# A change to a kernel

A Trainium2 kernel in raw Bass. Each change is traced through the code before it is run; then its result is given, and at the end why.

## The inputs

From the reference program:

~~~python
D_MODEL = 1024
BATCH = 1
SEQ = 512
DEPTH = 1
CHUNK = 64
D_CONV = 1024
CONV_WIDTH = 3
HEAD_DIM = 64
N_HEADS = 16
D_ATT = N_HEADS * HEAD_DIM
Q_BLOCK = 128
N_GROUPS = 4
EXPERTS_PER_GROUP = 8
N_EXPERTS = N_GROUPS * EXPERTS_PER_GROUP
TOP_K = 2
D_EXPERT = 512
MOE_BLOCK = 256
EPS = 1e-6
SPLITS = (D_CONV, D_CONV, D_CONV, D_ATT, D_ATT, D_ATT, N_HEADS, D_MODEL, D_MODEL)
D_IN_PROJ = sum(SPLITS)
DEPTH_2 = 2
RMS_EPS = 1e-6
M_HEADS = 4
M_HEAD_DIM = D_MODEL // 4
M_WIDTH = M_HEADS * M_HEAD_DIM
CONV_K = 4
P_GROUPS = 4
P_WINDOWS = (2, 4, 8, 16)
P_GROUP_DIM = D_MODEL // 4
P_WIDTH = P_GROUPS * P_GROUP_DIM
A_IN = 3 * M_WIDTH + 2 * M_HEADS + 2 * P_WIDTH
A_OUT_IN = M_WIDTH + P_WIDTH
C_HEADS = 8
QK_NOPE = 128
QK_ROPE = 64
QK_HEAD = QK_NOPE + QK_ROPE
V_HEAD = 128
Q_LORA = 384
KV_LORA = 256
C_WIDTH = C_HEADS * V_HEAD
C_IN = Q_LORA + KV_LORA + QK_ROPE + C_WIDTH
ROPE_THETA = 10000.0
N_A = (DEPTH_2 + 1) // 2
N_C = DEPTH_2 // 2
_drawn_inputs = setup_inputs
def setup_inputs(seed=0):
    out = dict(first_inputs(seed))
    for name, value in second_inputs(seed + 1).items():
        if name != "x":
            out[name + "_2"] = value
    return out
def setup_inputs(seed=0):
    import zlib
    import numpy as np
    out = dict(_drawn_inputs(seed))
    spreads = {}
    factors = {'conv_b': 3.604,
     'a_norm_g_2': 2.745,
     'a_conv_b_2': 4.515,
     'a_head_norm_g_2': 7.774,
     'a_skip_2': 8.0,
     'c_norm_g_2': 8.0,
     'c_q_norm_g_2': 8.0,
     'c_kv_norm_g_2': 8.0,
     'c_qn_g_2': 8.0,
     'c_kn_g_2': 8.0}
    for name, (base, spread) in spreads.items():
        noise = np.random.default_rng([zlib.crc32(name.encode()), seed]).standard_normal(out[name].shape)
        drawn = base * np.exp(spread * noise) if base else spread * noise
        out[name] = __import__('jax').numpy.asarray(drawn.astype(out[name].dtype))
    for name, factor in factors.items():
        out[name] = (out[name] * factor).astype(out[name].dtype)
    return out
~~~

## The kernel

This version passes the check below. Parts that the changes do not touch are left out, as marked.

~~~python
from contextlib import ExitStack
import numpy as np
import concourse.bass as bass
from concourse import mybir
F32 = mybir.dt.float32
F32R = mybir.dt.float32r
BF16 = mybir.dt.bfloat16
I32 = mybir.dt.int32
ALU = mybir.AluOpType
ACT = mybir.ActivationFunctionType
AX_X = mybir.AxisListType.X
P = 128
SEQ = 512
D = 1024
TT = SEQ // P
# ... lines 16 to 23 left out
CAP = 64
SPLIT_KC = KC - 1
TOPK = 2
OVF = SEQ * TOPK // CAP - 1
# ... lines 28 to 41 left out
BASE = 16512
SLICE = 8192
RINGS = 3
BIG = 16384
# ... lines 46 to 62 left out
def constants():
# ... lines 64 to 73 left out
    rows = np.arange(TOPK)[:, None] * SEQ + np.arange(TT)[None, :] * P
    c[:, C_ROW:C_SPARE] = rows.reshape(-1)[None, :] + r[:, None] + 1
    c[:, C_SPARE] = TOPK * SEQ + r + 1
# ... lines 77 to 85 left out
    n, steps, before = H1 * TT, [], ("qk", 0)
    after = {("qk", j): ("qk", j + 1) if j == 6 else ("gatt", j // 2) if j % 2 else ("v1", (j + 1) // 2) for j in range(1, 7)}
# ... lines 88 to 197 left out
def build_kernel(nc, t):
    with ExitStack() as ctx:
        def at(name, shape, dt, offset):
            return nc.alloc_sbuf_tensor_at(name, shape, dt, offset=offset)
        def big(name, i, dt=F32, shape=(P, KC, SEQ), extra=0):
            return at(name, list(shape), dt, A0 + i * BIG + extra)
        sems = {}
        def sem(name):
            if name not in sems:
                sems[name] = ctx.enter_context(nc.semaphore(name))
            return sems[name]
# ... lines 209 to 238 left out
        tok_w = misc("tok_w", [P, 2, TT], F32)
# ... lines 240 to 242 left out
        over = misc("over", [P, 32], I32)
# ... lines 244 to 261 left out
        q_both, q_high, k_high, k_low = (
            [[big(f"{name}{b}{x}", 2 + b, F32R, (P, SEQ), 2048 * (2 * n + x)) for x in range(2)] for b in range(2)]
# ... lines 264 to 292 left out
        xg = at("xg", [2 * CAP, D], F32, BASE + 2 * BIG)
        ys = [at(f"ys{p}", [CAP, D], F32, BASE + 2 * BIG + 8192 + 4096 * p) for p in range(2)]
# ... lines 295 to 316 left out
        hot = temp("hot", 4, (P, TOPK, TT, NG, EPG))
        hots = temp("hots", 5, (P, TT, NG, EPG), BF16)
        novf, incl, first, ones_e = (temp(n, 5, (P, NE), extra=512 + 128 * i) for i, n in enumerate(("novf", "incl", "first", "ones_e")))
        hot_block = temp("hot_block", 6, (P, TOPK * TT, NBLK))
        hot_slot = temp("hot_slot", 7, (P, TOPK * TT, CAP))
# ... lines 322 to 325 left out
        starts_e = temp("starts_e", 9, (P, TOPK * TT, NE))
# ... lines 327 to 360 left out
        cT_hi = big("cT_hi", 2, F32R, (P, 5, SEQ))
        cT_lo = big("cT_lo", 3, F32R, (P, 5, SEQ))
        qb = at("qb", [P, TT, 2, QKH], F32, A0 + 2 * BIG + 10240)
        kb = at("kb", [P, TT, 2, NOPE], F32, A0 + 3 * BIG + 10240)
        qnT, knT = big("qnT", 4, shape=(P, CH, SEQ)), big("knT", 6, shape=(P, CH, SEQ))
        qpT = big("qpT", 7, shape=(P, CH // 2, SEQ))
        kpT = big("kpT", 7, shape=(P, CH // 2, SEQ), extra=8192)
# ... lines 368 to 385 left out
        p3_t = [big(f"p3_t{b}", 2, shape=(P, SEQ), extra=2048 * b) for b in range(4)]
        rope_q, rope_k, rope_k_lo = ([temp(f"{name}0", n, dt=F32R), big(f"{name}1", 3, F32R, (P, SEQ), 2048 * m)]
# ... lines 388 to 390 left out
        x3_dram = nc.dram_tensor("x3_dram", (SEQ, D), F32).ap()
        h2_dram = nc.dram_tensor("h2_dram", (SEQ, D), F32).ap()
        y_dram = nc.dram_tensor("y_dram", (TOPK * SEQ + CAP, D), F32).ap()
# ... lines 394 to 477 left out
        order = outputs_in_order()
# ... lines 479 to 515 left out
        dve_step, act_step, pool_step = sem("dve_step"), sem("act_step"), sem("pool_step")
# ... lines 517 to 523 left out
        gathered = sem("gathered")
        scattered = sem("scattered")
# ... lines 526 to 549 left out
        def _(sp):
# ... lines 551 to 589 left out
                    sp.wait_ge(sem("gain_row_made"), 16)
                    sp.dma_start(g_ffn[:, :], gain_dram.rearrange("d o -> o d").to_broadcast([P, D])).then_inc(sem("g_ffn_loaded"), 16)
                load_slice(n)
            sp.dma_start(w_router[:, :, :], t["w_router"]).then_inc(router_loaded, 16)
            until_taken(sp, ("att_out", KC - 1))
            load_expert(0, 0)
            sp.wait_ge(results, order[("mix_out", 1, TT - 1)] + 1)
            sp.dma_start(ring_down[1][:, :, :], down_src(1)).then_inc(down_landed[1], 16)
            for tt in range(TT):
                sp.wait_ge(sem("h2_rows"), tt + 1)
                sp.dma_start(h2_dram[tt * P:(tt + 1) * P, :], h2g[:, tt, :]).then_inc(h2_stored, 16)
            sp.wait_ge(results, order[("logits", 0)] + 1)
            sp.dma_start(ring_up[1][:, :, :], up_src(1)).then_inc(up_landed[1], 16)
            sp.wait_ge(h2_stored, 16 * TT)
            sp.dma_start(ring_gate[1][:, :, :], gate_src(1)).then_inc(gate_landed[1], 16)
            sp.wait_ge(sem("over_made"), 1)
            sp.dma_start(gfin[:, :], t["norm_final_g"].unsqueeze(0).to_broadcast([P, D])).then_inc(gfin_loaded, 16)
            next_gate((None, 0), 0)
            next_up((None, 0), 0)
            with sp.Fori(0, NE // 2 - 2) as i:
                for k in range(2):
                    e, p = (i, 1 + k), (1 + k) % 2
                    next_gate(e, p)
                    next_up(e, p)
                    next_down(expert(e, -1), 1 - p)
            next_gate((None, NE - 3), 1)
            next_up((None, NE - 3), 1)
            next_down((None, NE - 4), 0)
            sp.wait_ge(gate_done, NE - 1)
            sp.dma_start(down_last[:, :, :], down_src(NE - 1)).then_inc(sem("last_down_landed"), 16)
            sp.wait_ge(up_done, NE)
            load_slice(slices1)
            load_slice(slices1 + 1)
            sp.wait_ge(down_done, NE - 1)
            load_slice(slices1 + 2)
            count, expert_of = over_values(sp)
            with sp.If(count > 0):
                with sp.Fori(0, OVF) as i:
                    with sp.If(count > i):
                        sp.wait_ge(sem("ovf_free"), i + 1)
                        e = expert_of(i)
                        sp.dma_start(ring_gate[0][:, :, :], gate_src(e)).then_inc(sem("ovf_gate"), 16)
                        sp.dma_start(ring_up[0][:, :, :], up_src(e)).then_inc(sem("ovf_up"), 16)
                        sp.dma_start(ring_down[0][:, :, :], down_src(e)).then_inc(sem("ovf_down"), 16)
            sp.wait_ge(moe_done, 1)
            y_v = y_dram[0:TOPK * SEQ, :].rearrange("(k t p) d -> k p t d", k=TOPK, p=P)
            for tt in range(TT):
                sp.dma_start(y1_tok[:, tt, :], y_v[0, :, tt, :]).then_inc(sem(f"y_loaded{tt}"), 16)
                sp.dma_start(y2_tok[:, tt, :], y_v[1, :, tt, :]).then_inc(sem(f"y_loaded{tt}"), 16)
            for tt in range(TT):
                sp.wait_ge(sem("x3_made"), tt + 1)
                sp.dma_start(x3_dram[tt * P:(tt + 1) * P, :], x1_tok[:, tt, :]).then_inc(x3_stored, 16)
            first3 = slice_no[("w_out2", 0, 0)]
            for n in range(slices1 + RINGS, n_slices):
                load_slice(n)
                if n == first3:
                    until_taken(sp, ("zp", KC - 1))
                    sp.wait_ge(x3_stored, 16 * TT)
                    sp.dma_start(x4_tok[:, :, :], tok_view(x3_dram)).then_inc(sem("x3_back"), 16)
                    for k, g in enumerate(("c_qn_rope_g", "c_kn_rope_g")):
                        sp.dma_start(gr[:, k, :], t[g].unsqueeze(0).to_broadcast([P, ROPE])).then_inc(sem("gr_loaded"), 16)
            for s in range(4):
                for tt in (2 * (s % 2), 2 * (s % 2) + 1):
                    until_taken(sp, ("out3", s // 2, tt))
                sp.dma_start(out_v[:, 2 * (s % 2):2 * (s % 2) + 2, 512 * (s // 2):512 * (s // 2) + 512],
                             x4_tok[:, 2 * (s % 2):2 * (s % 2) + 2, 512 * (s // 2):512 * (s // 2) + 512]).then_inc(sem("stored"), 16)
            sp.wait_ge(sem("stored"), 64)
        @block.gpsimd
        def _(pool):
            steps = [0]
            def step(ins):
                steps[0] += 1
                ins.then_inc(pool_step, 1)
                pool.wait_ge(pool_step, steps[0])
            pool.wait_ge(sem("neg_made"), 1)
            for j in range(KC):
                pool.wait_ge(sem("qk_hi"), 2 * j + 1)
                for x in range(2):
                    own, other, h = half_rows(x), half_rows(1 - x), 2 * j + x
                    nc.gpsimd.tensor_copy(q_high[j % 2][x][own, :], q_both[j % 2][x][own, :]).then_inc(sem("q_high_made"), 1)
# ... lines 670 to 681 stand in the diff
                pool.indirect_dma_start(out=xg[:, :], out_offset=None, in_=h2_dram,
                                        in_offset=bass.IndirectOffsetOnAxis(ap=get_row[:, :], axis=0),
                                        bounds_check=SEQ - 1, oob_is_err=False).then_inc(gathered, 16)
            def scatter(p):
                pool.indirect_dma_start(out=y_dram, out_offset=bass.IndirectOffsetOnAxis(ap=put_row[p][:, :], axis=0),
                                        in_=ys[p][:, :], in_offset=None,
                                        bounds_check=TOPK * SEQ - 1, oob_is_err=False).then_inc(scattered, 16)
            def get_pair(e):
                for x in range(2):
                    nc.gpsimd.tensor_copy(get_row[half_rows(x), :], table[:, bass.ds(each(expert(e, x), 1), 1), 0])\
                        .then_inc(sem("get_ready"), 1)
                pool.wait_ge(sem("get_ready"), each(e, 1, 2))
                pool.sem_inc(turn, 1)
                gather()
            def put(e, p):
                pool.wait_ge(y_made, each(e, 1, 1))
                pool.sem_inc(turn, 1)
                pool.wait_ge(scattered, each(e, 16, 32))
                pool.sem_inc(turn, 1)
                nc.gpsimd.tensor_copy(put_row[p][:, :], table[:, bass.ds(each(e, 1), 1), 1]).then_inc(sem("put_ready"), 1)
                pool.wait_ge(sem("put_ready"), each(e, 1, 1))
                pool.sem_inc(turn, 1)
                scatter(p)
            pool.wait_ge(sem("get_ready"), 2)
            pool.sem_inc(turn, 1)
            gather()
            pool.wait_ge(sem("table_made"), 1)
            pool.wait_ge(x_turned, 1)
            get_pair((None, 2))
            with pool.Fori(0, NE // 2 - 1) as i:
                pool.wait_ge(x_turned, i + 2)
                pool.sem_inc(turn, 1)
                get_pair((i, 4))
                for k in range(2):
                    put((i, k), k)
            put((None, NE - 2), 0)
            pool.wait_ge(scattered, 16 * NE)
            pool.sem_inc(turn, 1)
            nc.gpsimd.tensor_copy(put_row[1][:, :], table[:, NE - 1:NE, 1]).then_inc(sem("put_ready"), 1)
            pool.wait_ge(sem("put_ready"), NE)
            count, _ = over_values(pool)
            pool.wait_ge(y_made, NE)
            pool.sem_inc(turn, 1)
            scatter(1)
            pool.wait_ge(gathered, 16 * (NE // 2 + 1))
            pool.wait_ge(scattered, 16 * (NE + 2))
            nc.gpsimd.memset(pool_mark[:, 0:1], 0).then_inc(sem("ovf_free"), 1)
            with pool.If(count > 0):
                with pool.Fori(0, OVF) as i:
                    with pool.If(count > i):
                        pool.wait_ge(sem("ovf_free"), i + 1)
                        pool.sem_inc(turn, 1)
                        nc.gpsimd.tensor_copy(get_row[0:CAP, :], table[:, bass.ds(i + NE, 1), 0]).then_inc(sem("ovf_rows"), 1)
                        pool.wait_ge(sem("ovf_rows"), i * 2 + 1)
                        pool.sem_inc(turn, 1)
                        nc.gpsimd.tensor_copy(put_row[0][:, :], table[:, bass.ds(i + NE, 1), 1]).then_inc(sem("ovf_rows"), 1)
                        pool.wait_ge(sem("ovf_rows"), i * 2 + 2)
                        pool.sem_inc(turn, 1)
                        pool.indirect_dma_start(out=xg[0:CAP, :], out_offset=None, in_=h2_dram,
                                                in_offset=bass.IndirectOffsetOnAxis(ap=get_row[0:CAP, :], axis=0),
                                                bounds_check=SEQ - 1, oob_is_err=False).then_inc(sem("ovf_x"), 16)
                        pool.wait_ge(sem("ovf_ys"), i + 1)
                        pool.sem_inc(turn, 1)
                        pool.indirect_dma_start(out=y_dram, out_offset=bass.IndirectOffsetOnAxis(ap=put_row[0][:, :], axis=0),
                                                in_=ys[0][:, :], in_offset=None,
                                                bounds_check=TOPK * SEQ - 1, oob_is_err=False).then_inc(sem("ovf_out"), 16)
                        pool.wait_ge(sem("ovf_out"), i * 16 + 16)
                        pool.sem_inc(turn, 1)
                        nc.gpsimd.tensor_copy(put_row[1][:, :], put_row[0][:, :]).then_inc(sem("ovf_free"), 1)
            nc.gpsimd.memset(pool_mark[:, 1:2], 0).then_inc(moe_done, 1)
            for j in range(KC):
                pool.wait_ge(sem("xc_hi"), j + 1)
                nc.gpsimd.tensor_tensor(xcT_lo[:, j, :], xs_t[j % 2][:, :], xcT_hi[:, j, :].bitcast(F32), ALU.subtract)\
                    .then_inc(sem("xc_lo"), 1)
            for j in range(KC):
                if j == 0:
                    until_taken(pool, ("num", MH - 1, TT - 1))
                if j >= 2:
                    pool.wait_ge(sem("ya_made"), j - 1)
                nc.gpsimd.tensor_tensor(hx_t[j % 2][:, :], xcT_hi[:, j, :].bitcast(F32), xcT_lo[:, j, :].bitcast(F32), ALU.add)\
# ... lines 762 to 777 left out
        def _(act):
            steps, his, ssqs, roots, vars_ = [0], [0], [0], [0], [0]
            def step(ins):
                steps[0] += 1
                ins.then_inc(act_step, 1)
                act.wait_ge(act_step, steps[0])
# ... lines 784 to 965 left out
            nc.scalar.activation(sm[:, 6, 0:4], sm[:, 5, 0:4], ACT.Exp).then_inc(sem("router_e4"), 1)
# ... lines 967 to 1054 left out
            with act.If(count > 0):
                with act.Fori(0, OVF) as i:
                    with act.If(count > i):
# ... lines 1058 to 1061 left out
                        copy(ys[0][:, 0:512], bank[6][0:CAP, :])
                        copy(ys[0][:, 512:1024], bank[7][0:CAP, :]).then_inc(sem("ovf_ys"), 1)
# ... lines 1064 to 1122 left out
            for h in range(MH):
                src = until_made(act, ("mrow", h))
                act.wait_ge(sem("mdiag_made"), h + 1)
                for sb in range(TT):
# ... lines 1127 to 1133 left out
                    if sb < TT - 1:
                        ins = nc.scalar.activation(wexp[k % 2][:, P:(TT - sb) * P], src[:, (sb + 1) * P:SEQ], ACT.Exp, bias=a_col)
# ... lines 1136 to 1307 left out
        def _(pe):
# ... lines 1309 to 1509 left out
            for q in range(TOPK * TT):
                ins = pe.matmul(out[0:CAP, 0:NE], hot_slot[:, q, :], hot_block[:, q, 0:NE], start=q == 0, stop=q == TOPK * TT - 1)
# ... lines 1512 to 1514 left out
            for q in range(TOPK * TT):
                ins = pe.matmul(out[0:CAP, 0:NBLK - NE], hot_slot[:, q, :], hot_block[:, q, NE:], start=q == 0, stop=q == TOPK * TT - 1)
# ... lines 1517 to 1519 left out
            def turn_pair(c):
                rows = xg[:, :].rearrange("t (p c) -> t c p", c=KC)
                return pe.transpose(turned[:, c * P:(c + 1) * P], rows[:, c, :], ident)
            def turn_rows(done):
                rows = xg[0:CAP, :].rearrange("t (p c) -> t c p", c=KC)
# ... lines 1525 to 1689 left out
            for h in range(MH + 1):
                if h < MH:
# ... lines 1692 to 1694 left out
                    for sb in range(TT):
                        out = open_bank(pe, ("ST", h, sb))
                        n = (TT - sb) * P
                        for c in (2 * h, 2 * h + 1):
                            ins = pe.matmul(out[:, 0:n], k2T[:, c, sb * P:(sb + 1) * P], q2T[:, c, sb * P:SEQ],
# ... lines 1700 to 1811 left out
        def _(dve):
            steps, his, ssqs, norms = [0], [0], [0], [0]
            V = nc.vector
            def step(ins):
                steps[0] += 1
                ins.then_inc(dve_step, 1)
                dve.wait_ge(dve_step, steps[0])
# ... lines 1819 to 1864 left out
            def newton_steps(n):
# ... lines 1866 to 1868 left out
                step(V.reciprocal(r, root[:, 0:n]))
# ... lines 1870 to 1889 left out
            for jj in range(4):
                n = slice_no[("cc", jj)]
                split(n + 2, slices1)
                for j in (2 * jj, 2 * jj + 1):
# ... lines 1894 to 1899 left out
                    step(V.scalar_tensor_tensor(out=acc[:, 1:], in0=z[:, 0:SEQ - 1], scalar=vcol("conv_w1", j), in1=acc[:, 1:],
                                                op0=ALU.mult, op1=ALU.add))
                    took(V.scalar_tensor_tensor(out=acc[:, 2:], in0=z[:, 0:SEQ - 2], scalar=vcol("conv_w0", j), in1=acc[:, 2:],
# ... lines 1903 to 1967 left out
            for i, _, done, now, pt, o in plan:
# ... lines 1969 to 1987 left out
                if o is not None:
                    src = until_made(dve, ("O1", o))
                    until_taken(dve, ("S1", o))
                    step(V.reciprocal(inv_sum[:, o % 8:o % 8 + 1], row_sum[:, o % 8:o % 8 + 1]))
# ... lines 1992 to 1994 left out
            def attention(n_items, S, PT, O, max_of, pT_buf, gate_of, width, among):
                for i in range(n_items + LAG + 1):
# ... lines 1997 to 2004 left out
                    if 0 <= k < n_items:
                        src = until_made(dve, (O, k))
                        until_taken(dve, (S, k))
                        step(V.reciprocal(inv_sum[:, k % 8:k % 8 + 1], row_sum[:, k % 8:k % 8 + 1]))
# ... lines 2009 to 2064 left out
            on_q = lambda a, n: a.unsqueeze(2).to_broadcast([P, TOPK * TT, n])
            over_q = lambda a, n: a.unsqueeze(1).to_broadcast([P, TOPK * TT, n])
# ... lines 2067 to 2071 left out
            g_top, low, g_val, top1, top2, dif, e2, den = (sm[:, k, 0:4] for k in range(8))
# ... lines 2073 to 2091 left out
            step(V.tensor_reduce(g_val, eg[:, :, :], AX_X, ALU.add))
            step(V.reciprocal(g_val, g_val))
            src = until_made(dve, ("ranks", 0))
            of_expert = hot[:, :, :, :, :].rearrange("p k t g e -> p k t (g e)")
            wide2 = hot_slot[:, :, 0:NE].rearrange("p (k t) e -> p k t e", k=TOPK)
            V.tensor_scalar(counts[:, 8:], src[:, TT * NE:(TT + 1) * NE], -1.0, None, ALU.add)
            step(V.tensor_tensor(wide2, of_expert, src[:, 0:TT * NE].rearrange("p (t e) -> p t e", t=TT).unsqueeze(1)
                                 .to_broadcast([P, TOPK, TT, NE]), ALU.mult))
            step(V.tensor_reduce(counts[:, 0:8], hot_slot[:, :, 0:NE], AX_X, ALU.add))
            step(V.tensor_scalar(blocks[:, :], counts[:, :], 1.0 / CAP, 0.5 / CAP - 0.5, ALU.mult, ALU.add))
            step(V.tensor_scalar(blocks[:, :], blocks[:, :], ROUNDER, None, ALU.add))
            took(V.tensor_scalar(blocks[:, :], blocks[:, :], -ROUNDER, None, ALU.add), ("ranks", 0))
            until_taken(dve, ("ranks", 0))
            def low_half(lo, raw_, hi, e, half, hi_made_, lo_made_):
                n = hi.shape[1] // 2
                cs = slice(half * n, min(half * n + n, SPLIT_KC))
                dve.wait_ge(hi_made_, each(e, 2, 1 + half))
                V.tensor_tensor(lo[:, cs, :], raw_[:, cs, :], hi[:, cs, :].bitcast(F32), ALU.subtract).then_inc(lo_made_, 1)
            def gate_low_half(e, p, half):
                low_half(gate_lo[p], ring_gate[p], gate_hi, e, half, gate_hi_made, gate_lo_made)
            def gate_low(e, p):
                for half in range(2):
                    gate_low_half(e, p, half)
            def up_low(e, p):
                for half in range(2):
                    low_half(up_lo[p], ring_up[p], up_hi, e, half, up_hi_made, up_lo_made)
            def down_low(e, p):
                for half in range(2):
                    low_half(down_lo[p], ring_down[p], down_hi, e, half, down_hi_made, down_lo_made)
            def x_low(e, p):
                dve.wait_ge(x_hi_made, each(e, 1, 1))
                V.tensor_tensor(xs[p][:, :, CAP:], turned_of(p),
                                xs[p][:, :, 0:CAP].bitcast(F32), ALU.subtract).then_inc(x_lo_made, 1)
            def gated(e):
                dve.wait_ge(silu_made, each(e, 1, 1))
                V.tensor_tensor(hx[:, :, :], sg[:, :, :], bank[1][:, FC * CAP:].rearrange("p (f c) -> p f c", f=FC), ALU.mult)\
                    .then_inc(gated_made, 1)
            def hx_low(e):
                dve.wait_ge(hx_hi_made, each(e, 1, 1))
                V.tensor_tensor(hxs[:, :, CAP:], hx[:, :, :], hxs[:, :, 0:CAP].bitcast(F32), ALU.subtract).then_inc(hx_lo_made, 1)
            def y_sum(e, p):
                dve.wait_ge(y_low_made, each(e, 1, 1))
                dve.wait_ge(scattered, each(e, 16, 16))
                for a in range(2):
                    ins = V.tensor_tensor(ys[p][:, a * 512:(a + 1) * 512], bank[6 + a][0:CAP, :], y_low[:, a * 512:(a + 1) * 512], ALU.add)
                ins.then_inc(y_made, 1)
            def period(e, p):
                gated(expert(e, -1))
                hx_low(expert(e, -1))
                gate_low_half(expert(e, 1), 1 - p, 0)
                x_low(expert(e, 1), 1 - p)
                gate_low_half(expert(e, 1), 1 - p, 1)
                up_low(expert(e, 1), 1 - p)
                y_sum(expert(e, -1), 1 - p)
                down_low(e, p)
            start, slot, low_row, high_row = (sm[:, k, :] for k in range(10, 14))
            row = const[:, C_ROW:C_SPARE]
            V.scalar_tensor_tensor(out=slot, in0=blocks[:, 0:8], scalar=-float(CAP), in1=counts[:, 0:8], op0=ALU.mult, op1=ALU.add)
            step(V.scalar_tensor_tensor(out=low_row, in0=blocks[:, 0:8], scalar=0.5, in1=row, op0=ALU.is_lt, op1=ALU.mult))
            V.tensor_tensor(hot_slot[:, :, :], over_q(iota, CAP), on_q(slot, CAP), ALU.is_equal)
            V.tensor_tensor(hot_block[:, :, 0:NE], of_expert.rearrange("p k t e -> p (k t) e"), on_q(low_row, NE), ALU.mult)\
                .then_inc(sem("slots_made"), 1)
            step(V.tensor_scalar(novf[:, :], blocks[:, 8:], 0.0, None, ALU.max))
            step(V.tensor_tensor_scan(incl[:, :], ones_e[:, :], novf[:, :], 0.0, ALU.mult, ALU.add))
            step(V.tensor_tensor(first[:, :], incl[:, :], novf[:, :], ALU.subtract))
            V.tensor_tensor(twice[:, :], ident[:, 0:CAP], ident[:, CAP:2 * CAP], ALU.add)
            src = until_made(dve, ("table", 0))
            step(V.tensor_scalar(slot_p[:, :], src[0:CAP, 0:2], -1.0, 0.0, ALU.add, ALU.max))
            step(V.tensor_scalar(slot_q[:, :], slot_p[:, :], float(SEQ), -float(SEQ), ALU.is_ge, ALU.mult))
            for x in range(2):
                V.tensor_tensor(get_row[half_rows(x), :], slot_q[:, x:x + 1], slot_p[:, x:x + 1], ALU.add).then_inc(sem("get_ready"), 1)
            took(V.tensor_scalar(slot_r[:, 0:NE], src[0:CAP, 0:NE], -1.0, None, ALU.add), ("table", 0))
            V.memset(mark[:, 6:7], 0.0).then_inc(sem("routed"), 1)
            gate_low_half((None, 0), 0, 0)
            step(V.tensor_tensor(starts_e[:, :, :].rearrange("p (k t) e -> p k t e", k=TOPK), of_expert,
                                 first[:, :].unsqueeze(1).unsqueeze(1).to_broadcast([P, TOPK, TT, NE]), ALU.mult))
            V.tensor_reduce(start, starts_e[:, :, :], AX_X, ALU.add)
            step(V.tensor_tensor(high_row, row, low_row, ALU.subtract))
            step(V.tensor_tensor(start, start, blocks[:, 0:8], ALU.add))
            step(V.tensor_tensor(hot_block[:, :, NE:], over_q(iota[:, 1:17], 16), on_q(start, 16), ALU.is_equal))
            V.tensor_tensor(hot_block[:, :, NE:], hot_block[:, :, NE:], on_q(high_row, 16), ALU.mult).then_inc(sem("slots_made"), 1)
            gate_low_half((None, 0), 0, 1)
            src = until_made(dve, ("table", 1))
            took(V.tensor_scalar(slot_r[:, NE:], src[0:CAP, 0:NBLK - NE], -1.0, None, ALU.add), ("table", 1))
            until_taken(dve, ("table", 1))
            step(V.tensor_scalar(slot_u[:, :], slot_r[:, :], 0.0, None, ALU.is_lt))
            step(V.scalar_tensor_tensor(out=slot_u[:, :], in0=slot_u[:, :], scalar=const[0:CAP, C_SPARE:C_SPARE + 1], in1=slot_r[:, :],
                                        op0=ALU.mult, op1=ALU.add))
            step(V.tensor_scalar(slot_g[:, :], slot_u[:, :], float(SEQ), None, ALU.is_ge))
# ... lines 2181 to 2186 stand in the diff
            step(V.tensor_reduce(ovs[:, 0:16], ovt[:, :, :], AX_X, ALU.add))
            step(V.tensor_scalar(ovs[:, 0:16], ovs[:, 0:16], float(NE - 1), None, ALU.min))
# ... lines 2189 to 2199 stand in the diff
            up_low((None, 1), 1)
            with dve.Fori(0, NE // 2 - 1) as i:
                for k in range(2):
                    period((i, 1 + k), (1 + k) % 2)
            last = (None, NE - 1)
            gated(expert(last, -1))
            hx_low(expert(last, -1))
            low_half(down_lo_last, down_last, down_hi_last, last, 0, down_hi_made, down_lo_made)
            dve.wait_ge(hx_lo_made, NE - 1)
            gated(last)
            dve.wait_ge(hx_hi_made, NE)
            V.tensor_tensor(hxs_last[:, :, CAP:], hx[:, :, :], hxs_last[:, :, 0:CAP].bitcast(F32), ALU.subtract).then_inc(hx_lo_made, 1)
            low_half(down_lo_last, down_last, down_hi_last, last, 1, down_hi_made, down_lo_made)
            y_sum(expert(last, -1), 0)
            dve.wait_ge(y_low_made, NE)
            dve.wait_ge(scattered, 16 * NE)
            for a in range(2):
                ins = V.tensor_tensor(ys[1][:, a * 512:(a + 1) * 512], bank[(3, 5)[a]][0:CAP, :], y_low[:, a * 512:(a + 1) * 512], ALU.add)
            ins.then_inc(y_made, 1)
            count, _ = over_values(dve)
            with dve.If(count > 0):
                with dve.Fori(0, OVF) as i:
                    with dve.If(count > i):
                        dve.wait_ge(sem("ovf_turned"), i + 1)
                        V.tensor_copy(xT[:, :, :], bank[0][:, :].rearrange("p (c n) -> p c n", c=KC)).then_inc(sem("ovf_xt"), 1)
                        dve.wait_ge(sem("ovf_silu"), i + 1)
                        dve.wait_ge(sem("ovf_up_made"), i + 1)
                        V.tensor_tensor(hx[:, :, :], sg[:, :, :], bank[4][:, 0:FC * CAP].rearrange("p (f c) -> p f c", f=FC), ALU.mult)\
                            .then_inc(sem("ovf_hx"), 1)
            dve.wait_ge(moe_done, 1)
            split(slices1, n_slices)
            for tt in range(TT):
                dve.wait_ge(sem(f"y_loaded{tt}"), 32)
                step(V.scalar_tensor_tensor(out=x1_tok[:, tt, :], in0=y1_tok[:, tt, :], scalar=tok_w[:, 0, tt:tt + 1],
                                            in1=x1_tok[:, tt, :], op0=ALU.mult, op1=ALU.add))
                V.scalar_tensor_tensor(out=x1_tok[:, tt, :], in0=y2_tok[:, tt, :], scalar=tok_w[:, 1, tt:tt + 1],
                                       in1=x1_tok[:, tt, :], op0=ALU.mult, op1=ALU.add).then_inc(sem("x2_made"), 1)
                if tt == 0:
                    dve.wait_ge(gfin_loaded, 16)
                dve.wait_ge(sem("x2_made"), 2 * tt + 1)
                V.tensor_tensor(x2g_tok[:, tt, :], x1_tok[:, tt, :], gfin[:, :], ALU.mult).then_inc(sem("x2_made"), 1)
            ssqs[0] += 2 * TT
            dve.wait_ge(ssq_made, ssqs[0])
            step(V.tensor_scalar(var[:, 0:TT], ssq[:, 0:TT], 1.0 / D, EPS, ALU.mult, ALU.add))
            step(V.tensor_scalar(ssum[:, 0:TT], ssq[:, TT:2 * TT], 1.0 / D, None, ALU.mult))
            norms[0] += 1
            V.scalar_tensor_tensor(out=var[:, TT:2 * TT], in0=var[:, 0:TT], scalar=EPS, in1=ssum[:, 0:TT],
                                   op0=ALU.mult, op1=ALU.add).then_inc(var_made, 1)
            newton_steps(2 * TT)
            left_scaled(1, x2n_tok, x2g_tok, TT)
            V.tensor_copy(r_fin[:, :], rstd[:, 0:TT]).then_inc(sem("r_fin_made"), 1)
            V.memset(mark[:, 2:3], 0.0).then_inc(sem("r_fin_made"), 1)
            for j in range(KC):
                evict_lo(("hT", 1, j), hT_hi[1][:, j, :], hT_lo[1][:, j, :], vcol("a_norm_g", j))
            split(slices1 + 1, n_slices)
            for s in range(4):
                for j in (2 * s, 2 * s + 1):
                    src = until_made(dve, ("xm", j))
                    his[0] += 1
                    dve.wait_ge(hi_made, his[0])
                    V.tensor_tensor(xmT_lo[:, j, :], src[:, :], xmT_hi[:, j, :].bitcast(F32), ALU.subtract)
                    if j >= 2:
                        dve.wait_ge(sem("xc_hi"), j - 1)
                    cv = cv_t[j % 2]
                    step(V.tensor_scalar(cv[:, :], src[:, :], vcol("a_conv_w3", j), vcol("a_conv_b", j), ALU.mult, ALU.add))
                    for back in (1, 2, 3):
                        ins = V.scalar_tensor_tensor(out=cv[:, back:], in0=src[:, 0:SEQ - back], scalar=vcol(f"a_conv_w{3 - back}", j),
                                                     in1=cv[:, back:], op0=ALU.mult, op1=ALU.add)
                        if back < 3:
                            step(ins)
                    took(ins, ("xm", j))
                    if j == 2 * s:
                        split(slice_no[("xm", s)] + 2, n_slices)
            src = until_made(dve, ("gates", 0))
            split(slice_no[("gates", 0)] + 2, n_slices)
            split(slice_no[("om", 0, 0)] + 2, n_slices)
            dve.wait_ge(sem("xc_hi"), KC)
            step(V.memset(neg_m[:, :].bitcast(F32), 0.0))
            step(V.memset(g_one[:, :], 1.0))
            step(V.tensor_copy(g_i[:, :], src[P // 2:P // 2 + MH, :]))
# ... lines 2280 to 2307 left out
            for h in range(MH + 1):
# ... lines 2309 to 2328 left out
                if h >= 1:
                    g = h - 1
                    for tt in range(TT):
# ... lines 2332 to 2337 left out
                        step(V.reciprocal(den_t[:, 1:2], den_t[:, 0:1]))
# ... lines 2339 to 2362 left out
            def means(j):
# ... lines 2364 to 2366 left out
                for lev in range(j // 2 + 1):
                    back, nxt = 2 ** lev, ps_t[lev % 2]
                    V.tensor_copy(nxt[:, 0:back], cur[:, 0:back])
                    step(V.tensor_tensor(nxt[:, back:], cur[:, back:], cur[:, 0:SEQ - back], ALU.add))
# ... lines 2371 to 2566 left out
def kernel(**inputs):
# ... lines 2568 to 2607 left out
    t["out"] = nc.dram_tensor("out_x", (SEQ, D), F32, kind="ExternalOutput").ap()
    build_kernel(nc, t)
    r = run_bass_kernel_spmd(nc, [{f"in_{k}": v for k, v in arrays.items()}], core_ids=[0])
    return r.results[0]["out_x"].reshape(1, SEQ, D)
~~~

## The check

Each version is built for the chip and then run in the instruction-level simulator with its race detector on. The run must end, and the outputs must be finite and agree with the reference within bounds. A version can fail by a data race, a semaphore race, a deadlock, NaN or inf, wrong values, a read of memory that it has not written, or a refusal by the build. The simulator fills memory that was never written with NaN and refuses most reads of bytes that still belong to an earlier tile.

## Change 1, to the kernel above

~~~diff
--- before.py
+++ after.py
@@ -670,12 +670,9 @@
                     nc.gpsimd.tensor_copy(q_high[j % 2][x][other, :], pick_r[other, h:h + 1].to_broadcast([64, SEQ]))\
                         .then_inc(sem("q_high_made"), 1)
             pool.wait_ge(results, order[("mix_out", 1, TT - 1)] + 1)
+            step(nc.gpsimd.memset(xg[:, :], 0.0))
             for p in range(2):
-                step(nc.gpsimd.memset(ys[p][:, :], 0.0))
-                if p == 1:
-                    step(nc.gpsimd.memset(xg[:, :], 0.0))
-                pool.dma_start(y_dram[TOPK * SEQ:, :], ys[p][:, :]).then_inc(scattered, 16)
-                pool.wait_ge(scattered, 16 * (p + 1))
+                pool.dma_start(y_dram[TOPK * SEQ + p:TOPK * SEQ + p + 1, :], xg[p:p + 1, :]).then_inc(scattered, 16)
             pool.wait_ge(h2_stored, 16 * TT)
             pool.wait_ge(results, order[("logits", 0)] + 1)
             def gather():
@@ -2181,6 +2178,11 @@
             step(V.scalar_tensor_tensor(out=slot_g[:, :], in0=slot_g[:, :], scalar=-float(SEQ), in1=slot_u[:, :], op0=ALU.mult, op1=ALU.add))
             V.tensor_copy(table[:, :, 1], slot_u[:, :])
             V.tensor_copy(table[:, :, 0], slot_g[:, :]).then_inc(sem("table_made"), 1)
+            dve.wait_ge(sem("router_e4"), 1)
+            step(V.tensor_scalar(den, e2, 1.0, None, ALU.add))
+            step(V.reciprocal(den, den))
+            step(V.tensor_tensor(tok_w[:, 0, :], den, g_val, ALU.mult))
+            step(V.tensor_tensor(tok_w[:, 1, :], tok_w[:, 0, :], e2, ALU.mult))
             x_low((None, 0), 0)
             step(V.tensor_tensor(ovt[:, :, :], incl[:, :].unsqueeze(1).to_broadcast([P, 16, NE]),
                                  iota[:, 0:16].unsqueeze(2).to_broadcast([P, 16, NE]), ALU.is_le))
@@ -2189,11 +2191,6 @@
             step(V.tensor_copy(ovs[:, 16:17], incl[:, NE - 1:NE]))
             V.tensor_copy(over[:, 0:17], ovs[:, 0:17]).then_inc(sem("over_made"), 1)
             up_low((None, 0), 0)
-            dve.wait_ge(sem("router_e4"), 1)
-            step(V.tensor_scalar(den, e2, 1.0, None, ALU.add))
-            step(V.reciprocal(den, den))
-            step(V.tensor_tensor(tok_w[:, 0, :], den, g_val, ALU.mult))
-            step(V.tensor_tensor(tok_w[:, 1, :], tok_w[:, 0, :], e2, ALU.mult))
             down_low((None, 0), 0)
             x_low((None, 1), 1)
             gate_low((None, 1), 1)
~~~

### Trace

1. Hunks in order.
 - Pool prologue: both `ys[p]` memsets go, and one `memset(xg)` now comes first. The two 64-row stores `ys[p]` -> `y_dram[1024:]` become two one-row stores `xg[p:p+1, :]` -> `y_dram[1024+p]`. Each still adds 16 to `scattered`, but `pool.wait_ge(scattered, 16 * (p + 1))` is gone.
 - DVE: the `router_e4` wait and the four `den`/`tok_w` steps go in after `table_made`.
 - DVE: the same five lines leave the place after `up_low((None, 0), 0)`.

2. Shapes and legality. `xg` is [128, 1024] F32, 4096 bytes per partition at BASE+32768. `ys[0]` starts 8192 bytes above that, so the memset misses it. `xg[0:1, :]` and `y_dram[1024:1025, :]` are both [1, 1024], and row 1025 lies inside the 1088 rows of `y_dram`. A DMA from SBUF to DRAM on the Pool queue is legal.

3. Does anything need the zeroed `ys`? `y_sum` writes `ys[p][:, 0:512]` and `[:, 512:1024]` on all 64 partitions before `y_made`, and `scatter(p)` follows `y_made`. The overflow path writes both halves of `ys[0]` before `ovf_ys`. No read precedes a full write.

4. Does anything need all 64 spare rows of `y_dram`? Scatters carry `bounds_check=TOPK * SEQ - 1` with `oob_is_err=False`, so indices from 1024 up are dropped. The read-back takes `y_dram[0:TOPK * SEQ, :]`. The missing 62 rows are unread.

5. Memset to store: `step(...)` adds to `pool_step` and waits for it, so both stores read finished zeros. The `results` wait for `mix_out` still stands in front of the memset.

6. Store to gather. Store 0 reads `xg` partition 0 and store 1 reads partition 1. Next on Pool come `wait_ge(h2_stored, 64)`, the `logits` wait, the definitions, `wait_ge(sem("get_ready"), 2)`, a `turn` increment, and `gather()`, which writes `out=xg[:, :]` on all 128 partitions. Which of these waits proves that the stores have read their rows? `h2_stored` counts SP's stores of `h2g`; `logits` belongs to the router; `get_ready` counts DVE writes of `get_row`. None depends on `scattered`. The old loop ended with `scattered >= 32` before the first gather; the new one does not.

7. Could the shared Pool queue supply that order? The Trainium skill's DMA page says a later descriptor completing implies an earlier one has finished reading only within one queue of one SDMA engine; nothing orders DMAs across the 16 engines, and the order an author has is the completion semaphore. The one-row stores and the 128-row gather need not use the same engine for partitions 0 and 1. So the read of `xg[0:2]` and the gather's write are unordered. The values landing in rows 1024 and 1025 are never used, so the damage is a race, not a wrong output.

8. `scattered` itself. `y_sum(0, 0)` waits for 16·0+16 = 16. Formerly store 1 was issued only after store 0 had brought 16, so 16 had one meaning. Now both stores may be in flight, and parts of each, or store 1 alone, can make 16. Is there an outer order? DVE reaches that wait through the gather, the transposes and the matmuls, none of which waits for `scattered`. If nothing else orders both stores' counts before it, this is a second fault, a semaphore race, met later than the gather.

9. Later trips: `put(0)` waits for 32, both stores complete, then scatters to 48. `y_sum(1)` needs 32, and `put(1)` needs 48. At the end 16·(32+2) = 544 matches two stores and 32 scatters, so no deadlock comes from the count.

10. Moved `tok_w` steps. `e2` is `sm[:, 6, 0:4]`, written by the ACT Exp that increments `router_e4`; `g_val` was finished through `step`. The rows used between, `sm` 10 to 13, do not touch 2, 6 or 7. Every dependent line still goes through `step`. Could the earlier wait block? ACT's lines between the Exp and its neighbours are left out; the printed Exp needs only `sm[:, 5]`, made earlier. `x_low` and `over_made` are merely delayed. Nothing printed closes a cycle.

11. Weighing. The tok_w move looks sound, and so does dropping the `ys` zeroing. The lost wait leaves the first gather's write of `xg` unordered with the two one-row reads, and that is met first. The wait for 16 comes after it. A pass would need the detector to treat the two stores' reads and the gather's write as ordered by the Pool queue. The forecast is a data race on `xg`.

Verdict before the run: it fails with a data race (chance of passing: 22 in 100).

### Result

The version failed with a data race.

~~~text
RaceCondition: Single-core race (core 0)
WRITE(xg_159) without proper synchronization with prior op READ(xg_159) that updates scattered to 16, but this WRITE only waited on scattered >= 0. Both are SDMA packets (numbered per (queue, engine) ring, over the whole run, in the order their producers registered them): prior is packets on SWDGE queue 0 (qPoolDynamic) engines 0,1,2,3,4,5,6,7,8,9,10,11,12,13,14,15 (#0 on engine 0); current is packets on SWDGE queue 0 (qPoolDynamic) engines 0,1,2,3,4,5,6,7,8,9,10,11,12,13,14,15 (#2 on engine 0): the two DMAs spray these bytes over their engines differently (or the simulator does not know which [cut]
Prior Instruction I-715 :  PL DMACopy wait:S[pool_step]>=1 out=[dt.float32@y_dram_set+1048576:[[64, 16], [1, 1], [1, 64]]] in=[dt.float32@xg_159_set:[[1024, 1], [64, 16], [1, 64]]] queue=qPoolDynamic mode=Copy oob_is_err=True cce_op=AluOpType.bypass single_packet=False ant_dge_precooked=False  update:S[scattered]+=16
Current Instruction I-723 :  PL DMACopy out=[dt.float32@xg_159_set:[[1024, 128], [1, 1024]]] in=[dt.float32@h2_dram_set:[[1024, 512], [1, 1024]], dt.int32@get_row_78_set:[[1, 128], [1, 1]], R[Pool_val_511_721]] queue=qPoolDynamic mode=Copy oob_is_err=False cce_op=AluOpType.bypass single_packet=False ant_dge_precooked=False  update:S[gathered]+=16
~~~

## Trying a fix

Steps 6 and 7 found it: I-715 is the store for `p = 0` (element 1048576, row 1024), I-723 the first `gather()`, which had waited only for `scattered >= 0`. The message is cut.

~~~diff
--- before.py
+++ after.py
@@ -674,4 +674,5 @@
             for p in range(2):
                 pool.dma_start(y_dram[TOPK * SEQ + p:TOPK * SEQ + p + 1, :], xg[p:p + 1, :]).then_inc(scattered, 16)
+                pool.wait_ge(scattered, 16 * (p + 1))
             pool.wait_ge(h2_stored, 16 * TT)
             pool.wait_ge(results, order[("logits", 0)] + 1)
~~~

Pool now reaches `gather()` only after `scattered` has come to 32, so both row reads of `xg` precede its write. Store 1 follows the wait for 16, which gives that count one meaning. The total stays 544 and neither store depends on later work. The remaining risk is the earlier `router_e4` wait: left-out ACT lines before the Exp could likely close a cycle only if they need the delayed `x_low` or `over_made`. Chance of passing: 88 in 100.

The patched version passed the check.

The pass confirms that waiting for each store's 16 before going on closes the race. It also clears, for the simulator, the moved `router_e4` wait that the forecast feared because of left-out ACT lines; the patched version was not run on a chip. The patch cures the fault and keeps the one-row stores. It gives up the overlap of store 1 with store 0. No run tested the `tok_w` move alone.

## Why change 1 failed

The rule is the DMA page's: within one queue of one engine an earlier read precedes a later completion, but nothing orders DMAs across engines, so a shared Pool queue puts the gather's write after the store's read only for bytes that both DMAs move on the same engine. Before the change the two stores read `ys[p]` and not `xg`, and `pool.wait_ge(scattered, 16 * (p + 1))` ended each of them before Pool went on; the change made `xg` the source and took that wait away.

On a chip the overlap is possible, but it can only alter what lands in rows that nothing reads, so by the code no result is harmed (not run).

The trace in hindsight. The forecast was right; steps 6 and 7 decided it. One phrase in step 8 is false: "or store 1 alone, can make 16". By the DMA page all 16 engines post a +1 on this path, and each lands after every earlier write of its engine, so on every engine store 1's increment follows store 0's data and its +1. A mixture is possible only earlier: 8 engines that have posted for both stores give 16 while 8 still lack store 0; but the first gather follows both stores on the same queue, so once `gathered` has come to 16 both stores' counts have landed, and DVE reaches `y_sum` only behind that.

In the failing version that mixture endangers no data at `y_sum`, which writes `ys[0]`, because no store touches `ys`. No run reported the wait for 16, and DVE reaches it only behind `gathered` at 16, so the second fault of step 8 is not there. The counts of step 9 are right: 32, 48, and 16·(2+32) = 544. Step 10 leaned on left-out ACT lines, and the patched version passed with the `tok_w` move in place.

To carry over. When a completion wait is removed and a DMA's source becomes another buffer, look for the next write to that source and for a wait that proves the read done. A shared queue does not prove it when the two DMAs split the bytes differently over the engines.
